# A change to a kernel

A Trainium2 kernel in raw Bass. Each change is traced through the code before it is run; then its result is given, and at the end why.

## The inputs

From the reference program:

~~~python
D_MODEL = 1024
BATCH = 1
SEQ = 256
DEPTH = 2
DEC_BATCH = 1
DEC_SEQ = 256
PAST_LEN = 128
HEAD_DIM = 64
N_Q_HEADS = 8
N_KV_HEADS = 2
Q_PER_KV = N_Q_HEADS // N_KV_HEADS
ATTN_WIDTH = N_Q_HEADS * HEAD_DIM
KV_WIDTH = N_KV_HEADS * HEAD_DIM
WINDOW = 128
ATTN_BLOCK = 128
KEY_SPAN = ATTN_BLOCK + 2 * WINDOW
ROPE_THETA = 10000.0
SSD_HEADS = 16
SSD_HEAD_DIM = 64
SSD_WIDTH = SSD_HEADS * SSD_HEAD_DIM
SSD_GROUPS = 2
SSD_HEADS_PER_GROUP = SSD_HEADS // SSD_GROUPS
SSD_STATE = 128
SSD_CONV = 5
SSD_CHUNK = 128
XBC_WIDTH = SSD_WIDTH + 2 * SSD_GROUPS * SSD_STATE
MIX_WIDTH = ATTN_WIDTH + SSD_WIDTH
IN_PROJ_WIDTH = ATTN_WIDTH + 2 * KV_WIDTH + SSD_WIDTH + XBC_WIDTH + 2 * SSD_HEADS
D_FF = 2816
FFN_CONV = 3
DEEPNORM_ALPHA = (2 * DEPTH) ** 0.25
DEEPNORM_BETA = (8 * DEPTH) ** -0.25
EPS = 1e-5
MASK_VALUE = -1e30
kernel_name = "hymba_style_bidir_ssd_swa_encoder"
_drawn_inputs = setup_inputs
def setup_inputs(seed: int = 0) -> dict:
    key = jax.random.key(seed)
    ks = jax.random.split(key, 24)
    f32 = jnp.float32
    nrm = lambda k, shape: jax.random.normal(k, shape, dtype=f32)
    dt0 = jnp.exp(jax.random.uniform(ks[9], (DEPTH, 2, SSD_HEADS), dtype=f32,
                                     minval=math.log(1e-3), maxval=math.log(1e-1)))
    return {
        "x_prompt": nrm(ks[0], (BATCH, SEQ, D_MODEL)),
        "x_sample": nrm(ks[1], (DEC_BATCH, DEC_SEQ, D_MODEL)),
        "ln_in_g": 1.0 + 0.02 * nrm(ks[2], (D_MODEL,)),
        "ln_in_b": 0.02 * nrm(ks[3], (D_MODEL,)),
        "w_in": nrm(ks[4], (DEPTH, D_MODEL, IN_PROJ_WIDTH)) * D_MODEL ** -0.5,
        "attn_sink": 0.5 * nrm(ks[5], (DEPTH, N_Q_HEADS)),
        "ssd_conv_w": nrm(ks[6], (DEPTH, SSD_CONV, XBC_WIDTH)) * SSD_CONV ** -0.5,
        "ssd_conv_b": 0.02 * nrm(ks[7], (DEPTH, XBC_WIDTH)),
        "ssd_a_log": jnp.log(jax.random.uniform(ks[8], (DEPTH, 2, SSD_HEADS), dtype=f32, minval=1.0, maxval=16.0)),
        "ssd_dt_bias": dt0 + jnp.log(-jnp.expm1(-dt0)),
        "ssd_d": 1.0 + 0.02 * nrm(ks[10], (DEPTH, SSD_HEADS)),
        "ssd_norm_g": 1.0 + 0.02 * nrm(ks[11], (DEPTH, SSD_WIDTH)),
        "w_out": nrm(ks[12], (DEPTH, MIX_WIDTH, D_MODEL)) * (MIX_WIDTH ** -0.5 * DEEPNORM_BETA),
        "ln1_g": 1.0 + 0.02 * nrm(ks[13], (DEPTH, D_MODEL)),
        "ln1_b": 0.02 * nrm(ks[14], (DEPTH, D_MODEL)),
        "w_up": nrm(ks[15], (DEPTH, D_MODEL, 2 * D_FF)) * D_MODEL ** -0.5,
        "ffn_conv_w": nrm(ks[16], (DEPTH, FFN_CONV, D_FF)) * FFN_CONV ** -0.5,
        "ffn_conv_b": 0.02 * nrm(ks[17], (DEPTH, D_FF)),
        "w_down": nrm(ks[18], (DEPTH, D_FF, D_MODEL)) * (D_FF ** -0.5 * DEEPNORM_BETA),
        "ln2_g": 1.0 + 0.02 * nrm(ks[19], (DEPTH, D_MODEL)),
        "ln2_b": 0.02 * nrm(ks[20], (DEPTH, D_MODEL)),
    }
def setup_inputs(seed=0):
    import zlib
    import numpy as np
    out = dict(_drawn_inputs(seed))
    spreads = {}
    factors = {'attn_sink': 8.0,
     'ssd_conv_b': 4.431,
     'ssd_d': 8.0,
     'ssd_norm_g': 6.741,
     'ffn_conv_b': 8.0}
    for name, (base, spread) in spreads.items():
        noise = np.random.default_rng([zlib.crc32(name.encode()), seed]).standard_normal(out[name].shape)
        drawn = base * np.exp(spread * noise) if base else spread * noise
        out[name] = __import__('jax').numpy.asarray(drawn.astype(out[name].dtype))
    for name, factor in factors.items():
        out[name] = (out[name] * factor).astype(out[name].dtype)
    return out
~~~

## The kernel

This version passes the check below. Parts that the changes do not touch are left out, as marked.

~~~python
from contextlib import ExitStack
import numpy as np
import concourse.bass as bass
from concourse import mybir
F32 = mybir.dt.float32
F32R = mybir.dt.float32r
ALU = mybir.AluOpType
ACT = mybir.ActivationFunctionType
AX_X = mybir.AxisListType.X
P = 128
DEPTH, D_MODEL, SEQ, NSEQ = 2, 1024, 256, 2
TOK = NSEQ * SEQ
BLK = 128
NBLK = TOK // BLK
HEAD = 64
QPK = 4
SSD_HEADS, SSD_WIDTH, STATE = 16, 1024, 128
HPG = 8
D_FF = 2816
CT = D_MODEL // P
FT = D_FF // P
ALPHA = (2 * DEPTH) ** 0.25
EPS = 1e-5
MASK = -1e30
SCALE = HEAD ** -0.5
U_DT = 0
U_K, U_V, U_Q = 1, 2, 3
U_CONV = 7
N_CONV = 12
U_Z = U_CONV + N_CONV
U_OUT = 27
N_OUT = 12
U_UP = U_OUT + N_OUT
U_DOWN = U_UP + 2 * FT
UNITS = U_DOWN + FT
RING = 3
assert UNITS % RING == 0 and U_UP % RING == 0
TURNS = UNITS // RING
PM = {}
PF = {}
def _columns(table, widths):
    at = 0
    for name, w in widths:
        table[name] = (at, at + w)
        at += w
    return at
PM_W = _columns(PM, [("conv_w", N_CONV * 5), ("conv_b", N_CONV), ("norm_g", CT), ("sink", 8),
                     ("a_log", 32), ("dt_bias", 32), ("d", SSD_HEADS)])
PF_W = _columns(PF, [("conv_w", FT * 3), ("conv_b", FT), ("ln1_g", CT), ("ln1_b", CT),
                     ("ln2_g", CT), ("ln2_b", CT)])
CN = {}
CN_W = _columns(CN, [("ident", P), ("avg", P), ("upper", P), ("lower", P), ("after", P),
                     ("before", P), ("rot", P), ("cos", SEQ), ("sin", SEQ), ("eps", 1),
                     ("ln_g", CT), ("ln_b", CT)])
SEGS = [(t, g, d) for g in range(2) for t in range(NBLK) for d in range(2)]
ATTN = [(t, g) for t in range(NBLK) for g in range(2)]
A0 = 8
SEG_SLOTS = {17: [0], 18: [1, 2], 19: [3], 20: [4, 5], 21: [6, 7], 22: [8, 9], 23: [10], 24: [11, 12],
             25: [13], 26: [14, 15]}
SEG_LAG = 2
def seg_steps(k, ahead=True):
# ... lines 62 to 66 left out
        out += [("SC", k)]
    n = k - SEG_LAG
    if n >= 0:
        m, d = divmod(n, 2)
        out += [("SD", n)]
        out += [("YO", m)] if d == 0 else [("YA", m)]
    return out
def mixer_schedule():
    steps = []
    for n in range(U_OUT):
        i = n - A0
        segs = SEG_SLOTS.get(n, [])
        steps += [("G", n), ("E", n)]
# ... lines 80 to 89 left out
        if n - 1 == U_V:
            steps += [("VT", 0)]
        if n - 1 == U_K:
            steps += [("ROT", 4)]
        if U_Q <= n - 1 < U_Q + 4:
            steps += [("ROT", n - 1 - U_Q)]
        j = n - 1 - U_CONV
        if j in (0, 1) or 4 <= j < N_CONV:
            steps += [("T", j)]
        if j == 4:
            steps += [("CB", 0)]
        if j == 5:
            steps += [("CB", 1)]
        steps += [("S", n + RING)]
        if 0 <= i < 8:
            steps += [("AX", i)]
        steps += [("F", n)]
        if 0 <= i < 8:
            steps += [("AD", i), ("AN", i)]
        if 0 <= i - 1 < 8:
            steps += [("AP", i - 1)]
        if n in (16, 21):
            m = 0 if n == 16 else 4
            steps += [("XD", m), ("XW", m), ("XW", m + 1), ("DS", m), ("XD", m + 1), ("DS", m + 1),
                      ("XW", m + 2), ("XW", m + 3)]
        if n in (19, 24):
            m = 2 if n == 19 else 6
            steps += [("XD", m), ("DS", m), ("XD", m + 1), ("DS", m + 1)]
        if n in (17, 22):
            m = 0 if n == 17 else 4
            steps += [("ST", m), ("ST", m + 1)]
        if n in (18, 23):
            m = 2 if n == 18 else 6
            steps += [("ST", m), ("ST", m + 1)]
# ... lines 124 to 146 left out
SCHED = mixer_schedule()
LINKS = 14 + 5 + 8 + 4 * 8 + 1
def trunk(nc, x_t, units, pm_d, pf_d, cn_d, y_t):
    ctx = ExitStack()
    with ctx:
        def sb(name, shape, dt=F32):
            return ctx.enter_context(nc.sbuf_tensor(name, shape, dt))
        def sem(name):
            return ctx.enter_context(nc.semaphore(name))
# ... lines 156 to 159 left out
        whi = sb("whi", [P, RING, 1024], F32R)
        wlo = sb("wlo", [P, RING, 1024], F32R)
        hhi = sb("hhi", [P, CT, TOK], F32R)
        hlo = sb("hlo", [P, CT, TOK], F32R)
        dt = sb("dt", [P, NBLK, 32])
        la = sb("la", [P, NBLK, 32])
        dec = sb("dec", [P, NBLK, 2, SSD_HEADS])
        dd = sb("dd", [P, NBLK, 2, SSD_HEADS])
        neg_a = sb("neg_a", [P, 32])
        ast = sb("ast", [P, 2, 6, QPK])
        big_i = sb("big_i", [P, P], F32R)
        cut = sb("cut", [P, 2, P], F32R)
        KB = 1024
        arena_h = sb("arena_h", [P, CT * TOK])
        arena = sb("arena", [P, 102 * KB // 4])
        base_h = nc.sbuf_base - 102 * KB - CT * TOK * 4
        base = nc.sbuf_base - 102 * KB
        def at(name, kb, shape, dtype=F32, start=None):
            return nc.alloc_sbuf_tensor_at(name, shape, dtype, offset=(base if start is None else start) + int(kb * KB))
        h = at("h", 0, [P, CT, TOK], start=base_h)
        zs = at("zs", 0, [P, CT, TOK], start=base_h)
        bc = at("bc", 0, [P, 4, TOK])
        ropet = at("ropet", 0, [P, TOK])
# ... lines 183 to 191 left out
        p_t = [at("p_t0", 38, [P, 2, 512]), at("p_t1", 4, [P, 2, 512], start=base_h)]
        cv = at("cv", 8, [P, 2, TOK], start=base_h)
        xsc = at("xsc", 12, [P, 2, TOK], start=base_h)
        ahi = at("ahi", 42, [P, N_OUT, TOK], F32R)
        alo = at("alo", 66, [P, N_OUT, TOK], F32R)
        xs_tm = at("xs_tm", 50, [P, NBLK, SSD_WIDTH])
        cb = at("cb", 74, [P, 2, 8, P])
        xd = at("xd", 82, [P, 2, 2, 512])
        seg_r = [at("seg_r0", 90, [P, HPG, P]), at("seg_r1", 38, [P, HPG, P])]
        sp = at("sp", 90, [P, 8, 128])
        seg_e = [at("seg_e0", 94, [P, HPG, P]), at("seg_e1", 98, [P, HPG, P]), at("seg_e2", 34, [P, HPG, P])]
        sq = at("sq", 0, [P, CT, TOK])
        pair = at("pair", 16, [P, 6, TOK])
        std = at("std", 98, [P, TOK])
        uhi = at("uhi", 0, [P, FT, TOK], F32R)
        ulo = at("ulo", 44, [P, FT, TOK], F32R)
        gcv = at("gcv", 88, [P, TOK])
        gsg = at("gsg", 90, [P, TOK])
        guf = at("guf", 92, [P, TOK])
        ps = ctx.enter_context(nc.psum_tensor("ps", [P, 8, 512], F32))
        def f(view):
            return view.bitcast(F32)
        def cst(name, lo=0, hi=None):
            a, b = CN[name]
            return cn[:, a + lo:(b if hi is None else a + hi)]
        def pmc(name, lo=0, hi=None):
            a, b = PM[name]
            return pm[:, a + lo:(b if hi is None else a + hi)]
# ... lines 220 to 223 left out
        raw_loaded = [sem(f"raw_loaded{k}") for k in range(RING)]
        unit_hi, unit_split, unit_used = sem("unit_hi"), sem("unit_split"), sem("unit_used")
        y_stored = sem("y_stored")
        link = sem("dve_link")
        dt_copied, dt_abs, dt_exp = sem("dt_copied"), sem("dt_abs"), sem("dt_exp")
        dtx_done, la_done, dec_done = sem("dtx_done"), sem("la_done"), sem("dec_done")
        dd_done = sem("dd_done")
        conv_center, conv_taps = sem("conv_center"), sem("conv_taps")
        conv_tanh, silu_done = sem("conv_tanh"), sem("silu_done")
        aux_full, t_evac, cb_done = sem("aux_full"), sem("t_evac"), sem("cb_done")
        proj_copied, rope_sin, rope_done = sem("proj_copied"), sem("rope_sin"), sem("rope_done")
        v_done, tanh_done, zs_done = sem("v_done"), sem("tanh_done"), sem("zs_done")
        xw_done, y_full, st_done, xd_done = sem("xw_done"), sem("y_full"), sem("st_done"), sem("xd_done")
        yd_done, r_done, seg_full = sem("yd_done"), sem("r_done"), sem("seg_full")
        exp_done, w_done, seg_used = sem("exp_done"), sem("w_done"), sem("seg_used")
        yo_done, ya_done, gated = sem("yo_done"), sem("ya_done"), sem("gated")
        as_const, as_full, as_max = sem("as_const"), sem("as_full"), sem("as_max")
        as_exp, as_den, as_norm = sem("as_exp"), sem("as_den"), sem("as_norm")
        pt0_done, pt1_done, ah_done, al_done = sem("pt0_done"), sem("pt1_done"), sem("ah_done"), sem("al_done")
        rms_sq, rms_mm, rms_std = sem("rms_sq"), sem("rms_mm"), sem("rms_std")
        ssd_normed, sh_done, sl_done = sem("ssd_normed"), sem("sh_done"), sem("sl_done")
        h_rebuilt, acc_done, res_done = sem("h_rebuilt"), sem("acc_done"), sem("res_done")
        ln_mean, ln_cent, ln_sq, ln_sqmm = sem("ln_mean"), sem("ln_cent"), sem("ln_sq"), sem("ln_sqmm")
        ln_rstd = sem("ln_rstd")
        pair_sum, pair_sq = sem("pair_sum"), sem("pair_sq")
# ... lines 249 to 254 left out
        aux_counted, y_counted = {}, {}
        def take(use, free, counted, key, releases, counts=True):
            use[key] = len(free)
            free.append(releases)
            if counts:
                counted[key] = len(counted) + 1
        n_t = 0
        for what, i in SCHED:
# ... lines 263 to 272 left out
                aux(("T", i), [(t_evac, 10, n_t)])
            elif what == "VT":
                aux(("VT", 0), [(v_done, 1, 1)])
            elif what == "ROT":
                aux(("ROT", i), [(rope_sin, 5, (i + 1) % 5 + 1)])
            elif what == "AP":
                yy(("AP", i, 0), [(pt0_done, 8, i + 1)])
                yy(("AP", i, 1), [(pt1_done, 8, i + 1)])
            elif what == "AV":
                aux(("AV", i), [(al_done, 8, i + 1)])
            elif what == "RS" and i == 0:
                aux(("RS", 0), [(rms_std, 1, 1)], False)
            elif what == "ST":
                aux(("ST", i), [(st_done, 8, i + 1)])
# ... lines 287 to 292 left out
        AUX_N, Y_N = len(aux_counted), len(y_counted)
        def aux_bank(key):
            return 6 + aux_use[key] % 2
        def y_bank(key):
            return 4 + y_use[key] % 2
        def wait_aux_free(eng, L, key):
            n = aux_use[key] - 2
            if n >= 0:
                for s, per, count in aux_free[n]:
                    eng.wait_ge(s, L * per + count)
        def wait_y_free(eng, L, key):
            n = y_use[key] - 2
            if n >= 0:
                for s, per, count in y_free[n]:
                    eng.wait_ge(s, L * per + count)
        def wait_aux_full(eng, L, key):
            eng.wait_ge(aux_full, L * AUX_N + aux_counted[key])
        def wait_y_full(eng, L, key):
            eng.wait_ge(y_full, L * Y_N + y_counted[key])
        ACC_ORDER = [4, 5, 6, 7, 0, 1, 2, 3]
        MEANS = [0, 1, 3, 2, 4]
        MEANS_AFTER = {4: 0, 6: 1}
        block = ctx.enter_context(nc.Block())
        @block.sync
        def _(sp_eng):
            for k in range(CT // 2):
                c = ACC_ORDER[2 * k]
                sp_eng.dma_start(h[:, c:c + 2, :], x_t[:, c:c + 2, :]).then_inc(x_loaded[c // 2], 16)
            sp_eng.wait_ge(x_loaded[ACC_ORDER[4] // 2], 16)
            for j in range(RING):
                sp_eng.dma_start(raw[:, j, :], units[j]).then_inc(raw_loaded[j], 16)
            with sp_eng.Fori(1, DEPTH * TURNS) as g:
                for j in range(RING):
                    sp_eng.wait_ge(unit_split, g * RING + (j - RING + 1))
                    sp_eng.dma_start(raw[:, j, :], units[g * RING + j]).then_inc(raw_loaded[j], 16)
            for j in range(RING):
                sp_eng.wait_ge(unit_split, (DEPTH * TURNS - 1) * RING + j + 1)
                sp_eng.dma_start(raw[:, j, :], units[j]).then_inc(raw_loaded[j], 16)
            for c in range(CT):
                sp_eng.wait_ge(y_ready, c + 1)
                sp_eng.dma_start(y_t[:, c, :], h[:, c, :]).then_inc(y_stored, 16)
            sp_eng.wait_ge(y_stored, CT * 16)
        @block.gpsimd
        def _(pool):
            def pair_sums(idx, res_count):
                for q in range(3):
                    if res_count is None:
                        pool.wait_ge(x_loaded[ACC_ORDER[2 * q] // 2], 16)
                    else:
                        pool.wait_ge(res_done, res_count + 2 * q + 2)
                    nc.gpsimd.tensor_tensor(pair[:, q, :], h[:, ACC_ORDER[2 * q], :], h[:, ACC_ORDER[2 * q + 1], :],
                                            ALU.add).then_inc(pair_sum, 1)
                for q in range(3):
                    pool.wait_ge(ln_sq, idx * CT + 2 * q + 2)
                    nc.gpsimd.tensor_tensor(pair[:, 3 + q, :], sq[:, 2 * q, :], sq[:, 2 * q + 1, :],
                                            ALU.add).then_inc(pair_sq, 1)
            pool.dma_start(cn[:], cn_d).then_inc(cn_loaded, 16)
            pair_sums(0, None)
            with pool.Fori(0, DEPTH) as L:
                pool.wait_ge(h_ready, (L * 2 + 1) * CT)
                pool.dma_start(pm[:], pm_d[L]).then_inc(pm_loaded, 16)
                pool.dma_start(pf[:], pf_d[L]).then_inc(pf_loaded, 16)
                pool.wait_ge(pm_loaded, L * 16 + 16)
                for what, i in SCHED:
                    if what == "AN":
                        pool.wait_ge(as_den, L * 8 + i + 1)
                        nc.gpsimd.tensor_tensor(sc[i % 2][:], sc[i % 2][:],
                                                ast[:, i % 2, 5, :].unsqueeze(2).broadcast_to((P, QPK, SEQ)),
                                                ALU.mult).then_inc(as_norm, 1)
                    elif what in ("XD", "XW", "DS"):
                        g, t = divmod(i, NBLK)
                        x = xs_tm[:, t, g * 512:(g + 1) * 512].rearrange("p (h c) -> p h c", c=HEAD)
                        scaled = (P, HPG, HEAD)
                        if i in (0, NBLK) and what == "XD":
                            pool.wait_ge(t_evac, L * 10 + 6 + 4 * g)
                            pool.wait_ge(dd_done, L + 1)
                        if what == "XD":
                            if i >= 2:
                                pool.wait_ge(seg_used, L * 16 + 2 * i - 2)
                            for d in range(2):
                                a0 = d * SSD_HEADS + g * HPG
# ... lines 374 to 376 left out
                        elif what == "XW":
                            if i == 0:
                                pool.wait_ge(as_full, L * 8 + 8)
                            if g == 1:
                                wait_aux_full(pool, L, ("ST", i - NBLK))
                            nc.gpsimd.tensor_tensor(xw[:, t, :].rearrange("p (h c) -> p h c", c=HEAD), x,
                                                    dd[:, t, t % 2, g * HPG:(g + 1) * HPG].unsqueeze(2).broadcast_to(scaled),
# ... lines 384 to 401 left out
        def _(act):
            A = nc.scalar.activation
            def split_hi(turn, slot, first=False):
                act.wait_ge(raw_loaded[slot], turn * 16 + 16)
                A(whi[:, slot, :], raw[:, slot, :], ACT.Copy).then_inc(unit_hi, 1)
            def split_next(L, n, more=0):
                act.wait_ge(unit_used, L * UNITS + n + 1 + more * RING)
                split_hi(L * TURNS + (n // RING + 1) + more, n % RING)
            def layer_norm(idx, bet, between=None):
                for c in range(CT):
                    act.wait_ge(ln_cent, idx * CT + c + 1)
                    A(sq[:, c, :], h[:, c, :], ACT.Square).then_inc(ln_sq, 1)
                if between:
                    between()
                act.wait_ge(ln_sqmm, idx + 1)
                A(std[:], ps[:, 5, :], ACT.Sqrt, bias=cst("eps")).then_inc(ln_std, 1)
                for c in range(CT):
                    act.wait_ge(ln_scaled, idx * CT + c + 1)
                    A(hhi[:, c, :], h[:, c, :], ACT.Identity, bias=bet[:, c:c + 1]).then_inc(ln_hi, 1)
# ... lines 421 to 424 left out
            def first_splits():
                for j in range(2):
                    split_hi(0, j)
            layer_norm(0, cst("ln_b"), first_splits)
            split_hi(0, 2)
            with act.Fori(0, DEPTH) as L:
                act.wait_ge(pm_loaded, L * 16 + 16)
                for what, i in SCHED:
# ... lines 433 to 455 left out
                    elif what == "SILU":
                        act.wait_ge(conv_taps, L * 4 * N_CONV + 4 * i + 4)
                        if i == 0:
                            act.wait_ge(rope_done, L * 5 + 5)
# ... lines 460 to 462 left out
                        A(dst, cv[:, i % 2, :], ACT.Tanh, scale=0.5).then_inc(conv_tanh, 1)
                    elif what == "SP":
                        act.wait_ge(dt_abs, L + 1)
                        A(sp[:, 2, :], sp[:, 1, :], ACT.Exp, scale=-1.0).then_inc(dt_exp, 1)
                        A(neg_a[:], pmc("a_log"), ACT.Exp).then_inc(dt_exp, 1)
                    elif what == "SM":
                        wait_aux_full(act, L, ("SM", 0))
                        A(dec[:].rearrange("p t d h -> p (t d h)"), ps[:, aux_bank(("SM", 0)), 0:128],
                          ACT.Exp).then_inc(dec_done, 1)
                    elif what == "T":
                        wait_aux_full(act, L, ("T", i))
                        dst = b_tm[:, :, i * P:(i + 1) * P] if i < 2 else xs_tm[:, :, (i - 4) * P:(i - 3) * P]
                        A(dst, ps[:, aux_bank(("T", i)), :].rearrange("p (t c) -> p t c", c=P),
                          ACT.Copy, scale=0.5).then_inc(t_evac, 1)
                    elif what == "VT":
                        wait_aux_full(act, L, ("VT", 0))
                        A(v_tm[:], ps[:, aux_bank(("VT", 0)), :].rearrange("p (t c) -> p t c", c=P),
                          ACT.Copy).then_inc(v_done, 1)
                    elif what == "ST":
                        t = i % NBLK
                        wait_aux_full(act, L, ("ST", i))
                        if i >= NBLK:
                            wait_y_full(act, L, ("YO", (i - NBLK) ^ 1))
                        A(st[:, t, :], ps[:, aux_bank(("ST", i)), :], ACT.Copy).then_inc(st_done, 1)
                    elif what == "SE":
                        act.wait_ge(seg_full, L * 16 + i + 1)
                        if i >= 3:
                            act.wait_ge(seg_used, L * 16 + i - 2)
                        A(seg_e[i % 3][:].rearrange("p h q -> p (h q)"),
                          ps[:, 2:4, :].rearrange("p b n -> p (b n)"), ACT.Exp).then_inc(exp_done, 1)
                    elif what == "AX":
                        act.wait_ge(as_max, L * 8 + i + 1)
                        if i >= 2:
                            wait_y_full(act, L, ("AP", i - 2, 1))
                        for j in range(QPK):
                            A(sc[i % 2][:, j, :], ps[:, 2 + j // 2, (j % 2) * SEQ:(j % 2 + 1) * SEQ], ACT.Exp, scale=SCALE,
                              bias=ast[:, i % 2, 1, j:j + 1], accum_out=ast[:, i % 2, 3, j:j + 1])
                        A(ast[:, i % 2, 4, :], ast[:, i % 2, 2, :], ACT.Exp).then_inc(as_exp, 1)
                    elif what == "AP":
                        wait_y_full(act, L, ("AP", i, 0))
                        if i >= 2:
                            wait_aux_full(act, L, ("AV", i - 2))
                        A(p_t[i % 2][:, 0, :], ps[:, y_bank(("AP", i, 0)), :], ACT.Copy).then_inc(pt0_done, 1)
                    elif what == "AV":
                        t, g = ATTN[i]
                        rows = slice(g * HEAD, (g + 1) * HEAD)
                        wait_aux_full(act, L, ("AV", i))
                        A(ahi[rows, 0:QPK, t * BLK:(t + 1) * BLK],
                          ps[rows, aux_bank(("AV", i)), :].rearrange("p (j q) -> p j q", q=BLK),
                          ACT.Copy).then_inc(ah_done, 1)
                    elif what == "RS":
                        act.wait_ge(gated, L * 8 + (4 if i < 4 else 8))
# ... lines 515 to 517 left out
                    elif what == "RMS":
                        act.wait_ge(rms_mm, L * CT + CT)
                        A(std[:], ps[:, aux_bank(("RS", 0)), :], ACT.Sqrt, bias=cst("eps")).then_inc(rms_std, 1)
                    elif what == "RN":
                        act.wait_ge(ssd_normed, L * CT + i + 1)
                        A(ahi[:, QPK + i, :], zs[:, i, :], ACT.Copy).then_inc(sh_done, 1)
                split_next(L, U_UP - 1)
                act.wait_ge(pf_loaded, L * 16 + 16)
# ... lines 526 to 554 left out
        def _(pe):
            mm = nc.tensor.matmul
            def three(out, slot, cols, xhi, xlo, start, stop):
                mm(out, whi[:, slot, cols], xhi, start=start, stop=False)
                mm(out, whi[:, slot, cols], xlo, start=False, stop=False)
                return mm(out, wlo[:, slot, cols], xhi, start=False, stop=stop)
            def by_columns(slot, bank):
                for c in range(CT):
                    last = three(ps[:, bank, :], slot, slice(c * P, (c + 1) * P), hhi[:, c, :], hlo[:, c, :],
                                 c == 0, c == CT - 1)
                last.then_inc(unit_used, 1)
            def first_units(norm):
                for c in range(CT):
                    pe.wait_ge(h_ready, norm * CT + c + 1)
                    for k in range(2):
                        last = three(ps[:, k, :], k, slice(c * P, (c + 1) * P), hhi[:, c, :], hlo[:, c, :],
                                     c == 0, c == CT - 1)
                        if c == CT - 1:
                            last.then_inc(unit_used, 1)
# ... lines 574 to 588 left out
            def mean(idx, q, res_count):
                if q < 3:
                    pe.wait_ge(pair_sum, idx * 3 + q + 1)
                    x = pair[:, q, :]
                else:
# ... lines 594 to 600 left out
                    if res_count is not None:
                        pe.wait_ge(res_done, res_count + 2)
                last = mm(ps[:, 4, :], cst("avg"), x, start=(q == MEANS[0]), stop=(q == MEANS[-1]))
                if q == MEANS[-1]:
                    last.then_inc(ln_mean, 1)
            def squares(idx):
                for q in range(5):
                    if q < 3:
                        pe.wait_ge(pair_sq, idx * 3 + q + 1)
                        x = pair[:, 3 + q, :]
                    else:
                        pe.wait_ge(ln_sq, idx * CT + CT - 4 + q)
                        x = sq[:, CT - 5 + q, :]
                    last = mm(ps[:, 5, :], cst("avg"), x, start=(q == 0), stop=(q == 4))
                last.then_inc(ln_sqmm, 1)
            pe.wait_ge(cn_loaded, 16)
            for q in MEANS:
                mean(0, q, None)
            squares(0)
            with pe.Fori(0, DEPTH) as L:
                for what, i in SCHED:
# ... lines 622 to 626 left out
                    elif what == "G" and i < U_OUT:
                        if i == 2:
                            pe.wait_ge(dt_copied, L + 1)
                        elif U_CONV <= i - 2 < U_Z:
                            pe.wait_ge(conv_taps, L * 4 * N_CONV + 4 * (i - 2 - U_CONV) + 4)
                        elif U_K <= i - 2 < U_CONV:
                            pe.wait_ge(proj_copied, L * 6 + i - 2 - U_K + 1)
# ... lines 634 to 693 left out
                    elif what == "ROT":
                        pe.wait_ge(proj_copied, L * 6 + (1 if i == 4 else 3 + i))
                        wait_aux_free(pe, L, (what, i))
                        mm(ps[:, aux_bank((what, i)), :], cst("rot"), qk[:, i, :], start=True,
                           stop=True).then_inc(aux_full, 1)
                    elif what == "ST":
                        g, t = divmod(i, NBLK)
                        pe.wait_ge(xw_done, L * 8 + i + 1)
                        wait_aux_free(pe, L, (what, i))
                        mm(ps[:, aux_bank((what, i)), :], b_tm[:, t, g * STATE:(g + 1) * STATE],
                           xw[:, t, :], start=True, stop=True).then_inc(aux_full, 1)
                    elif what == "YO":
                        g, t = divmod(i, NBLK)
                        pe.wait_ge(st_done, L * 8 + (i ^ 1) + 1)
                        wait_y_free(pe, L, (what, i))
                        mm(ps[:, y_bank((what, i)), :], bc[:, 2 + g, t * BLK:(t + 1) * BLK],
                           st[:, t ^ 1, :], start=True, stop=True).then_inc(y_full, 1)
                    elif what == "SB":
                        t, g, d = SEGS[i]
                        pe.wait_ge(r_done, L * 16 + i + 1)
                        if i >= 1:
                            pe.wait_ge(exp_done, L * 16 + i)
                        else:
                            pe.wait_ge(as_exp, L * 8 + 8)
                        for n in range(2):
                            last = mm(ps[:, 2 + n, :], cst("after" if d == 0 else "before"),
                                      seg_r[i % 2][:, 4 * n:4 * n + 4, :].rearrange("p h q -> p (h q)"), start=True, stop=True)
                        last.then_inc(seg_full, 1)
                    elif what == "SD":
                        t, g, d = SEGS[i]
                        m = i // 2
                        pe.wait_ge(xd_done, L * 16 + 2 * m + 2)
                        pe.wait_ge(w_done, L * 16 + i + 1)
# ... lines 727 to 771 left out
                                last = nc.tensor.transpose(ps[:, y_bank((what, i, kt)), j * BLK:(j + 1) * BLK],
                                                           sc[i % 2][:, j, kt * P:(kt + 1) * P], ident)
                            last.then_inc(y_full, 1)
                    elif what == "AV":
                        t, g = ATTN[i]
                        pe.wait_ge(v_done, L + 1)
                        pe.wait_ge(pt0_done, L * 8 + i + 1)
                        pe.wait_ge(pt1_done, L * 8 + i + 1)
                        wait_aux_free(pe, L, (what, i))
                        for kt in range(2):
                            last = mm(ps[g * HEAD:(g + 1) * HEAD, aux_bank((what, i)), :],
                                      v_tm[:, (t // 2) * 2 + kt, g * HEAD:(g + 1) * HEAD], p_t[i % 2][:, kt, :],
                                      start=(kt == 0), stop=(kt == 1))
                        last.then_inc(aux_full, 1)
# ... lines 786 to 794 left out
                def glu(I, p):
                    k = I * RING + p
                    pe.wait_ge(glu_done, L * FT + k + 1)
                    for half in range(2):
                        n = U_UP + 2 * p + half
                        pe.wait_ge(unit_split, L * UNITS + I * 2 * RING + (n + 1))
                        by_columns(n % RING, 2 * (p % RING) + half)
# ... lines 802 to 804 left out
                def down(k, n, start=False, residuals=None):
                    pe.wait_ge(unit_split, L * UNITS + k + (U_DOWN + 1))
                    pe.wait_ge(glu_ready, L * FT + k + 1)
                    if start:
                        pe.wait_ge(glu_done, L * FT + FT + RING)
                    if isinstance(k, int):
                        xhi, xlo = uhi[:, k, :], ulo[:, k, :]
                    else:
                        xhi = uhi[:, bass.ds(k, 1), :].rearrange("p a n -> p (a n)")
                        xlo = ulo[:, bass.ds(k, 1), :].rearrange("p a n -> p (a n)")
                    by_rows((U_DOWN + n) % RING, xhi, xlo, start, residuals, norm=L * 2 + 2)
# ... lines 816 to 823 left out
        def _(dve):
            V = nc.vector
            def split_lo(slot, count):
                dve.wait_ge(unit_hi, count)
                V.tensor_tensor(wlo[:, slot, :], raw[:, slot, :], f(whi[:, slot, :]), ALU.subtract).then_inc(unit_split, 1)
            def split_next(L, n, more=0):
                split_lo(n % RING, L * UNITS + (n + RING + 1) + more * RING)
            def residual(L, first, acc, rebuilt):
                for n, c in enumerate(ACC_ORDER):
                    if n < CT - 1:
                        dve.wait_ge(acc_done, acc + n + 1)
                    else:
                        dve.wait_ge(unit_used, first)
                    dve.wait_ge(rebuilt, L * CT + c + 1)
                    V.scalar_tensor_tensor(out=h[:, c, :], in0=h[:, c, :], scalar=ALPHA, in1=ps[:, c, :],
                                           op0=ALU.mult, op1=ALU.add).then_inc(res_done, 1)
            def low(idx, c, bet):
                dve.wait_ge(ln_hi, idx * CT + c + 1)
                V.scalar_tensor_tensor(out=hlo[:, c, :], in0=h[:, c, :], scalar=bet[:, c:c + 1],
                                       in1=f(hhi[:, c, :]), op0=ALU.add, op1=ALU.subtract).then_inc(h_ready, 1)
# ... lines 844 to 860 left out
            def first_splits():
                for j in range(2):
                    split_lo(j, j + 1)
# ... lines 864 to 867 left out
            with dve.Fori(0, DEPTH) as L:
                count = [0]
                def chain(ins):
                    count[0] += 1
                    ins.then_inc(link, 1)
                    dve.wait_ge(link, L * LINKS + count[0])
                dve.wait_ge(pm_loaded, L * 16 + 16)
                for what, i in SCHED:
# ... lines 876 to 904 left out
                    elif what == "SP":
# ... lines 906 to 924 left out
                        chain(V.scalar_tensor_tensor(out=dt[:].rearrange("p t c -> p (t c)"), in0=PL, scalar=2.0,
                                                     in1=MX, op0=ALU.mult, op1=ALU.add))
                        V.scalar_tensor_tensor(out=la[:], in0=dt[:], scalar=-1.0,
                                               in1=neg_a[:].unsqueeze(1).broadcast_to((P, NBLK, 32)),
                                               op0=ALU.mult, op1=ALU.mult).then_inc(la_done, 1)
                    elif what == "SM":
                        dve.wait_ge(dec_done, L + 1)
                        V.tensor_tensor(dd[:].rearrange("p t d h -> p (t d h)"), dt[:].rearrange("p t c -> p (t c)"),
                                        dec[:].rearrange("p t d h -> p (t d h)"), ALU.mult).then_inc(dd_done, 1)
                    elif what == "CB":
                        wait_aux_full(dve, L, (what, i))
                        src = ps[:, aux_bank((what, i)), :].rearrange("p (n q) -> p n q", q=P)
                        for d, m in enumerate(("upper", "lower")):
# ... lines 938 to 940 left out
                    elif what == "ROT":
# ... lines 942 to 946 left out
                        if n:
                            dve.wait_ge(rope_done, L * 5 + n)
                        V.tensor_tensor(tt, r, cst("sin").unsqueeze(1).broadcast_to((P, NSEQ, SEQ)), ALU.mult).then_inc(rope_sin, 1)
                        chain(V.tensor_tensor(x, x, cst("cos").unsqueeze(1).broadcast_to((P, NSEQ, SEQ)), ALU.mult))
                        dve.wait_ge(rope_sin, L * 5 + n + 1)
                        V.tensor_tensor(qk[:, i, :], qk[:, i, :], ropet[:], ALU.add).then_inc(rope_done, 1)
                    elif what == "SA":
                        t, g, d = SEGS[i]
                        if i == 1:
                            wait_aux_full(dve, L, ("AV", 7))
                        if i >= 2:
                            dve.wait_ge(seg_full, L * 16 + i - 1)
                        a0 = d * SSD_HEADS + g * HPG
                        V.tensor_tensor(seg_r[i % 2][:], cst("upper" if d == 0 else "lower").unsqueeze(1).broadcast_to((P, HPG, P)),
                                        la[:, t, a0:a0 + HPG].unsqueeze(2).broadcast_to((P, HPG, P)),
                                        ALU.mult).then_inc(r_done, 1)
                    elif what == "SC":
                        t, g, d = SEGS[i]
                        dve.wait_ge(exp_done, L * 16 + i + 1)
                        if i == 0:
                            dve.wait_ge(cb_done, L * 4 + 4)
# ... lines 968 to 994 left out
                    elif what == "AM":
# ... lines 996 to 1001 left out
                        chain(V.tensor_scalar(minus, top, -1.0, None, ALU.mult))
                        V.tensor_tensor(sink_in, sink, top, ALU.subtract).then_inc(as_max, 1)
                    elif what == "AD":
                        dve.wait_ge(as_exp, L * 8 + i + 1)
                        if i >= 2:
                            dve.wait_ge(as_norm, L * 8 + i - 1)
                        den = ast[:, i % 2, 5, :]
                        chain(V.tensor_tensor(den, ast[:, i % 2, 3, :], ast[:, i % 2, 4, :], ALU.add))
                        V.reciprocal(den, den).then_inc(as_den, 1)
                    elif what == "AP":
                        wait_y_full(dve, L, (what, i, 1))
                        if i >= 2:
                            wait_aux_full(dve, L, ("AV", i - 2))
                        V.tensor_copy(p_t[i % 2][:, 1, :], ps[:, y_bank((what, i, 1)), :]).then_inc(pt1_done, 1)
                    elif what == "AV":
                        t, g = ATTN[i]
                        rows = slice(g * HEAD, (g + 1) * HEAD)
                        dve.wait_ge(ah_done, L * 8 + i + 1)
                        V.tensor_tensor(alo[rows, 0:QPK, t * BLK:(t + 1) * BLK],
                                        ps[rows, aux_bank((what, i)), :].rearrange("p (j q) -> p j q", q=BLK),
                                        f(ahi[rows, 0:QPK, t * BLK:(t + 1) * BLK]), ALU.subtract).then_inc(al_done, 1)
                    elif what == "RMS":
                        dve.wait_ge(rms_std, L + 1)
# ... lines 1025 to 1091 left out
    def by_columns(w):
        n = w.shape[1] // P
        return w.reshape(CT, P, n, P).transpose(2, 1, 0, 3).reshape(n, P, D_MODEL)
    def channels(v):
        return v.reshape(-1, P).T
    def everywhere(v):
        return np.broadcast_to(v.reshape(1, -1), (P, v.size))
# ... lines 1099 to 1134 left out
def kernel(**inputs):
# ... lines 1136 to 1139 left out
    for name, a in lay_out(**{k: np.asarray(v) for k, v in inputs.items()}).items():
        a = np.ascontiguousarray(a)
        arrays[f"in_{name}"] = a
        args.append(nc.dram_tensor(f"in_{name}", a.shape, mybir.dt.from_np(a.dtype), kind="ExternalInput").ap())
    y_t = nc.dram_tensor("out_y", (P, CT, TOK), F32, kind="ExternalOutput").ap()
# ... lines 1145 to 1149 left out
~~~

## The check

Each version is built for the chip and then run in the instruction-level simulator with its race detector on. The run must end, and the outputs must be finite and agree with the reference within bounds. A version can fail by a data race, a semaphore race, a deadlock, NaN or inf, wrong values, a read of memory that it has not written, or a refusal by the build. The simulator fills memory that was never written with NaN and refuses most reads of bytes that still belong to an earlier tile.

## Change 1, to the kernel above

~~~diff
--- before.py
+++ after.py
@@ -70,6 +70,8 @@
         m, d = divmod(n, 2)
         out += [("SD", n)]
         out += [("YO", m)] if d == 0 else [("YA", m)]
+    if k % 2 and 2 <= (k + 1) // 2 < 8:
+        out += [("XD", (k + 1) // 2), ("DS", (k + 1) // 2)]
     return out
 def mixer_schedule():
     steps = []
@@ -93,13 +95,6 @@
             steps += [("ROT", 4)]
         if U_Q <= n - 1 < U_Q + 4:
             steps += [("ROT", n - 1 - U_Q)]
-        j = n - 1 - U_CONV
-        if j in (0, 1) or 4 <= j < N_CONV:
-            steps += [("T", j)]
-        if j == 4:
-            steps += [("CB", 0)]
-        if j == 5:
-            steps += [("CB", 1)]
         steps += [("S", n + RING)]
         if 0 <= i < 8:
             steps += [("AX", i)]
@@ -108,13 +103,18 @@
             steps += [("AD", i), ("AN", i)]
         if 0 <= i - 1 < 8:
             steps += [("AP", i - 1)]
-        if n in (16, 21):
-            m = 0 if n == 16 else 4
-            steps += [("XD", m), ("XW", m), ("XW", m + 1), ("DS", m), ("XD", m + 1), ("DS", m + 1),
-                      ("XW", m + 2), ("XW", m + 3)]
-        if n in (19, 24):
-            m = 2 if n == 19 else 6
-            steps += [("XD", m), ("DS", m), ("XD", m + 1), ("DS", m + 1)]
+        j = n - 1 - U_CONV
+        if j in (0, 1) or 4 <= j < N_CONV:
+            steps += [("T", j)]
+        if j == 4:
+            steps += [("CB", 0)]
+        if j == 5:
+            steps += [("CB", 1)]
+        if n == 16:
+            steps += [("XD", 0), ("XW", 0), ("XW", 1), ("XD", 1), ("DS", 0), ("DS", 1), ("XW", 2), ("XW", 3)]
+        if n in (20, 21):
+            m = 4 if n == 20 else 6
+            steps += [("XW", m), ("XW", m + 1)]
         if n in (17, 22):
             m = 0 if n == 17 else 4
             steps += [("ST", m), ("ST", m + 1)]
@@ -163,6 +163,8 @@
         hlo = sb("hlo", [P, CT, TOK], F32R)
         dt = sb("dt", [P, NBLK, 32])
         la = sb("la", [P, NBLK, 32])
+        la_hi = sb("la_hi", [P, NBLK, 32], F32R)
+        la_lo = sb("la_lo", [P, NBLK, 32], F32R)
         dec = sb("dec", [P, NBLK, 2, SSD_HEADS])
         dd = sb("dd", [P, NBLK, 2, SSD_HEADS])
         neg_a = sb("neg_a", [P, 32])
@@ -170,10 +172,11 @@
         big_i = sb("big_i", [P, P], F32R)
         cut = sb("cut", [P, 2, P], F32R)
         KB = 1024
+        ARENA_KB = 110
         arena_h = sb("arena_h", [P, CT * TOK])
-        arena = sb("arena", [P, 102 * KB // 4])
-        base_h = nc.sbuf_base - 102 * KB - CT * TOK * 4
-        base = nc.sbuf_base - 102 * KB
+        arena = sb("arena", [P, ARENA_KB * KB // 4])
+        base_h = nc.sbuf_base - ARENA_KB * KB - CT * TOK * 4
+        base = nc.sbuf_base - ARENA_KB * KB
         def at(name, kb, shape, dtype=F32, start=None):
             return nc.alloc_sbuf_tensor_at(name, shape, dtype, offset=(base if start is None else start) + int(kb * KB))
         h = at("h", 0, [P, CT, TOK], start=base_h)
@@ -197,11 +200,12 @@
         xs_tm = at("xs_tm", 50, [P, NBLK, SSD_WIDTH])
         cb = at("cb", 74, [P, 2, 8, P])
         xd = at("xd", 82, [P, 2, 2, 512])
-        seg_r = [at("seg_r0", 90, [P, HPG, P]), at("seg_r1", 38, [P, HPG, P])]
+        seg_hi = [at("seg_hi0", 90, [P, HPG, P], F32R), at("seg_hi1", 38, [P, HPG, P], F32R)]
+        seg_lo = [at("seg_lo0", 102, [P, HPG, P], F32R), at("seg_lo1", 106, [P, HPG, P], F32R)]
         sp = at("sp", 90, [P, 8, 128])
         seg_e = [at("seg_e0", 94, [P, HPG, P]), at("seg_e1", 98, [P, HPG, P]), at("seg_e2", 34, [P, HPG, P])]
         sq = at("sq", 0, [P, CT, TOK])
-        pair = at("pair", 16, [P, 6, TOK])
+        pair = at("pair", 16, [P, 5, TOK])
         std = at("std", 98, [P, TOK])
         uhi = at("uhi", 0, [P, FT, TOK], F32R)
         ulo = at("ulo", 44, [P, FT, TOK], F32R)
@@ -227,7 +231,7 @@
         link = sem("dve_link")
         dt_copied, dt_abs, dt_exp = sem("dt_copied"), sem("dt_abs"), sem("dt_exp")
         dtx_done, la_done, dec_done = sem("dtx_done"), sem("la_done"), sem("dec_done")
-        dd_done = sem("dd_done")
+        dd_done, la_high, la_split, r_low = sem("dd_done"), sem("la_high"), sem("la_split"), sem("r_low")
         conv_center, conv_taps = sem("conv_center"), sem("conv_taps")
         conv_tanh, silu_done = sem("conv_tanh"), sem("silu_done")
         aux_full, t_evac, cb_done = sem("aux_full"), sem("t_evac"), sem("cb_done")
@@ -239,7 +243,7 @@
         yo_done, ya_done, gated = sem("yo_done"), sem("ya_done"), sem("gated")
         as_const, as_full, as_max = sem("as_const"), sem("as_full"), sem("as_max")
         as_exp, as_den, as_norm = sem("as_exp"), sem("as_den"), sem("as_norm")
-        pt0_done, pt1_done, ah_done, al_done = sem("pt0_done"), sem("pt1_done"), sem("ah_done"), sem("al_done")
+        pt_done, ah_done, al_done = sem("pt_done"), sem("ah_done"), sem("al_done")
         rms_sq, rms_mm, rms_std = sem("rms_sq"), sem("rms_mm"), sem("rms_std")
         ssd_normed, sh_done, sl_done = sem("ssd_normed"), sem("sh_done"), sem("sl_done")
         h_rebuilt, acc_done, res_done = sem("h_rebuilt"), sem("acc_done"), sem("res_done")
@@ -276,8 +280,8 @@
             elif what == "ROT":
                 aux(("ROT", i), [(rope_sin, 5, (i + 1) % 5 + 1)])
             elif what == "AP":
-                yy(("AP", i, 0), [(pt0_done, 8, i + 1)])
-                yy(("AP", i, 1), [(pt1_done, 8, i + 1)])
+                yy(("AP", i, 0), [(pt_done, 8, i + 1)])
+                yy(("AP", i, 1), [(pt_done, 8, i + 1)])
             elif what == "AV":
                 aux(("AV", i), [(al_done, 8, i + 1)])
             elif what == "RS" and i == 0:
@@ -312,6 +316,7 @@
         ACC_ORDER = [4, 5, 6, 7, 0, 1, 2, 3]
         MEANS = [0, 1, 3, 2, 4]
         MEANS_AFTER = {4: 0, 6: 1}
+        SQUARES = [("tile", 0), ("tile", 1), ("pair", 0), ("pair", 1), ("tile", 6), ("tile", 7)]
         block = ctx.enter_context(nc.Block())
         @block.sync
         def _(sp_eng):
@@ -342,9 +347,9 @@
                         pool.wait_ge(res_done, res_count + 2 * q + 2)
                     nc.gpsimd.tensor_tensor(pair[:, q, :], h[:, ACC_ORDER[2 * q], :], h[:, ACC_ORDER[2 * q + 1], :],
                                             ALU.add).then_inc(pair_sum, 1)
-                for q in range(3):
-                    pool.wait_ge(ln_sq, idx * CT + 2 * q + 2)
-                    nc.gpsimd.tensor_tensor(pair[:, 3 + q, :], sq[:, 2 * q, :], sq[:, 2 * q + 1, :],
+                for q in range(2):
+                    pool.wait_ge(ln_sq, idx * CT + 2 * q + 4)
+                    nc.gpsimd.tensor_tensor(pair[:, 3 + q, :], sq[:, 2 * q + 2, :], sq[:, 2 * q + 3, :],
                                             ALU.add).then_inc(pair_sq, 1)
             pool.dma_start(cn[:], cn_d).then_inc(cn_loaded, 16)
             pair_sums(0, None)
@@ -359,6 +364,17 @@
                         nc.gpsimd.tensor_tensor(sc[i % 2][:], sc[i % 2][:],
                                                 ast[:, i % 2, 5, :].unsqueeze(2).broadcast_to((P, QPK, SEQ)),
                                                 ALU.mult).then_inc(as_norm, 1)
+                    elif what == "SA":
+                        t, g, d = SEGS[i]
+                        if i == 0:
+                            pool.wait_ge(la_split, L + 1)
+                        if i >= 2:
+                            pool.wait_ge(seg_full, L * 16 + i - 1)
+                        a0 = d * SSD_HEADS + g * HPG
+                        nc.gpsimd.tensor_tensor(seg_lo[i % 2][:],
+                                                cst("upper" if d == 0 else "lower").unsqueeze(1).broadcast_to((P, HPG, P)),
+                                                f(la_lo[:, t, a0:a0 + HPG]).unsqueeze(2).broadcast_to((P, HPG, P)),
+                                                ALU.mult).then_inc(r_low, 1)
                     elif what in ("XD", "XW", "DS"):
                         g, t = divmod(i, NBLK)
                         x = xs_tm[:, t, g * 512:(g + 1) * 512].rearrange("p (h c) -> p h c", c=HEAD)
@@ -466,6 +482,8 @@
                         A(sp[:, 2, :], sp[:, 1, :], ACT.Exp, scale=-1.0).then_inc(dt_exp, 1)
                         A(neg_a[:], pmc("a_log"), ACT.Exp).then_inc(dt_exp, 1)
                     elif what == "SM":
+                        act.wait_ge(la_done, L + 1)
+                        A(la_hi[:], la[:], ACT.Copy).then_inc(la_high, 1)
                         wait_aux_full(act, L, ("SM", 0))
                         A(dec[:].rearrange("p t d h -> p (t d h)"), ps[:, aux_bank(("SM", 0)), 0:128],
                           ACT.Exp).then_inc(dec_done, 1)
@@ -499,10 +517,11 @@
                               bias=ast[:, i % 2, 1, j:j + 1], accum_out=ast[:, i % 2, 3, j:j + 1])
                         A(ast[:, i % 2, 4, :], ast[:, i % 2, 2, :], ACT.Exp).then_inc(as_exp, 1)
                     elif what == "AP":
-                        wait_y_full(act, L, ("AP", i, 0))
+                        wait_y_full(act, L, ("AP", i, 1))
                         if i >= 2:
                             wait_aux_full(act, L, ("AV", i - 2))
-                        A(p_t[i % 2][:, 0, :], ps[:, y_bank(("AP", i, 0)), :], ACT.Copy).then_inc(pt0_done, 1)
+                        assert y_bank(("AP", i, 0)) == 4
+                        A(p_t[i % 2][:], ps[:, 4:6, :], ACT.Copy).then_inc(pt_done, 1)
                     elif what == "AV":
                         t, g = ATTN[i]
                         rows = slice(g * HEAD, (g + 1) * HEAD)
@@ -604,14 +623,14 @@
                 if q == MEANS[-1]:
                     last.then_inc(ln_mean, 1)
             def squares(idx):
-                for q in range(5):
-                    if q < 3:
-                        pe.wait_ge(pair_sq, idx * 3 + q + 1)
-                        x = pair[:, 3 + q, :]
+                for q, (what, n) in enumerate(SQUARES):
+                    if what == "pair":
+                        pe.wait_ge(pair_sq, idx * 2 + n + 1)
+                        x = pair[:, 3 + n, :]
                     else:
-                        pe.wait_ge(ln_sq, idx * CT + CT - 4 + q)
-                        x = sq[:, CT - 5 + q, :]
-                    last = mm(ps[:, 5, :], cst("avg"), x, start=(q == 0), stop=(q == 4))
+                        pe.wait_ge(ln_sq, idx * CT + n + 1)
+                        x = sq[:, n, :]
+                    last = mm(ps[:, 5, :], cst("avg"), x, start=(q == 0), stop=(q == len(SQUARES) - 1))
                 last.then_inc(ln_sqmm, 1)
             pe.wait_ge(cn_loaded, 16)
             for q in MEANS:
@@ -711,13 +730,16 @@
                     elif what == "SB":
                         t, g, d = SEGS[i]
                         pe.wait_ge(r_done, L * 16 + i + 1)
+                        pe.wait_ge(r_low, L * 16 + i + 1)
                         if i >= 1:
                             pe.wait_ge(exp_done, L * 16 + i)
                         else:
                             pe.wait_ge(as_exp, L * 8 + 8)
                         for n in range(2):
-                            last = mm(ps[:, 2 + n, :], cst("after" if d == 0 else "before"),
-                                      seg_r[i % 2][:, 4 * n:4 * n + 4, :].rearrange("p h q -> p (h q)"), start=True, stop=True)
+                            for part in (seg_hi, seg_lo):
+                                last = mm(ps[:, 2 + n, :], cut[:, 1 - d, :],
+                                          part[i % 2][:, 4 * n:4 * n + 4, :].rearrange("p h q -> p (h q)"),
+                                          start=(part is seg_hi), stop=(part is seg_lo))
                         last.then_inc(seg_full, 1)
                     elif what == "SD":
                         t, g, d = SEGS[i]
@@ -775,8 +797,7 @@
                     elif what == "AV":
                         t, g = ATTN[i]
                         pe.wait_ge(v_done, L + 1)
-                        pe.wait_ge(pt0_done, L * 8 + i + 1)
-                        pe.wait_ge(pt1_done, L * 8 + i + 1)
+                        pe.wait_ge(pt_done, L * 8 + i + 1)
                         wait_aux_free(pe, L, (what, i))
                         for kt in range(2):
                             last = mm(ps[g * HEAD:(g + 1) * HEAD, aux_bank((what, i)), :],
@@ -928,6 +949,8 @@
                                                in1=neg_a[:].unsqueeze(1).broadcast_to((P, NBLK, 32)),
                                                op0=ALU.mult, op1=ALU.mult).then_inc(la_done, 1)
                     elif what == "SM":
+                        dve.wait_ge(la_high, L + 1)
+                        V.tensor_tensor(la_lo[:], la[:], f(la_hi[:]), ALU.subtract).then_inc(la_split, 1)
                         dve.wait_ge(dec_done, L + 1)
                         V.tensor_tensor(dd[:].rearrange("p t d h -> p (t d h)"), dt[:].rearrange("p t c -> p (t c)"),
                                         dec[:].rearrange("p t d h -> p (t d h)"), ALU.mult).then_inc(dd_done, 1)
@@ -957,8 +980,8 @@
                         if i >= 2:
                             dve.wait_ge(seg_full, L * 16 + i - 1)
                         a0 = d * SSD_HEADS + g * HPG
-                        V.tensor_tensor(seg_r[i % 2][:], cst("upper" if d == 0 else "lower").unsqueeze(1).broadcast_to((P, HPG, P)),
-                                        la[:, t, a0:a0 + HPG].unsqueeze(2).broadcast_to((P, HPG, P)),
+                        V.tensor_tensor(seg_hi[i % 2][:], cst("upper" if d == 0 else "lower").unsqueeze(1).broadcast_to((P, HPG, P)),
+                                        f(la_hi[:, t, a0:a0 + HPG]).unsqueeze(2).broadcast_to((P, HPG, P)),
                                         ALU.mult).then_inc(r_done, 1)
                     elif what == "SC":
                         t, g, d = SEGS[i]
@@ -1008,11 +1031,6 @@
                         den = ast[:, i % 2, 5, :]
                         chain(V.tensor_tensor(den, ast[:, i % 2, 3, :], ast[:, i % 2, 4, :], ALU.add))
                         V.reciprocal(den, den).then_inc(as_den, 1)
-                    elif what == "AP":
-                        wait_y_full(dve, L, (what, i, 1))
-                        if i >= 2:
-                            wait_aux_full(dve, L, ("AV", i - 2))
-                        V.tensor_copy(p_t[i % 2][:, 1, :], ps[:, y_bank((what, i, 1)), :]).then_inc(pt1_done, 1)
                     elif what == "AV":
                         t, g = ATTN[i]
                         rows = slice(g * HEAD, (g + 1) * HEAD)
~~~

### Trace

**Step 1. Hunks in order.**
- `seg_steps`: for odd k, appends XD and DS of m=(k+1)//2, m = 2..7.
- `mixer_schedule`: T and CB move behind AP. The n==16 list is reordered. XW 4,5 go to n==20 and XW 6,7 to n==21. The XD/DS pairs at 19, 21 and 24 go.
- SBUF: new `la_hi`, `la_lo`; arena 102 to 110 KiB; `seg_r` becomes `seg_hi` and `seg_lo` (102, 106 KiB); `pair` has five tiles.
- Semaphores: `la_high`, `la_split` and `r_low` are new; `pt_done` replaces `pt0_done` and `pt1_done`.
- Norm squares: two Pool pairs and four single tiles.
- Pool: an SA branch writes `seg_lo`.
- ACT: SM writes `la_hi`; AP copies banks 4 and 5 together.
- PE: SB does hi and lo products with `cut`; AV waits `pt_done`.
- DVE: SM writes `la_lo`; SA writes `seg_hi`; the AP branch goes.

**Step 2. Space.** In bytes: `whi`+`wlo` 24576, `hhi`+`hlo` 32768, `arena_h` 16384, arena 112640, dt/la/la_hi/la_lo/dec/dd 3072, neg_a 128, ast 192, big_i 512, cut 1024. The left-out declarations would be `raw` 12288 (assuming fp32, RING x 1024), `cn` 1425x4=5700, `pm` 672, `pf` 480. The sum is 210436, against about 208 KiB usable by the Trainium skill's SBUF page. About 2.5 KiB remains, so it fits on that reading. `seg_lo` ends at 110 KiB, inside the arena, and no printed view reaches past 102 KiB otherwise.

**Step 3. Squares.** q=0: Pool waits `idx*CT + 4` and reads sq 2,3. q=1: it waits +6 and reads sq 4,5. They write pair 3 and 4, the last legal index. PE sums tiles 0,1, pairs (2,3),(4,5), tiles 6,7, each tile behind `ln_sq >= idx*CT+n+1` and each pair behind `idx*2+n+1`. All eight are covered once; start is q=0 and stop q=5.

**Step 4. Is `la` split before use?** DVE signals `la_done`; ACT waits it, writes `la_hi`, signals `la_high`; DVE waits that, writes `la_lo`, signals `la_split`. ACT needs nothing from DVE's SM, so there is no cycle. Pool SA 0 waits `la_split, L + 1`. In trip L=1, DVE's overwrite of `la_lo` follows its SC 15, which waited `exp_done` 16; that follows SE 15, `seg_full` 16 and `r_low` 16, so Pool's old reads are over. DVE's `seg_hi` reads `la_hi` after its own `la_high` wait.

**Step 5. SB.** `seg_hi` and `seg_lo` slots i%2 are refilled only after `seg_full >= 16L+i-1`, that is SB i-2. SB waits both `r_done` and `r_low`. Both operands are F32R; each bank opens with hi and closes with lo. GpSimd touches SBUF only. `seg_hi1` at 38 KiB overlays `p_t0`; DVE's SA 1 waits aux_full of AV 7, after AV 6 on PE. `cut`'s contents are in left-out lines; `1 - d` would need cut[1]=after and cut[0]=before, which an attention edge mask would also use, but the print cannot show it.

**Step 6. AP.** For i=0 the uses are 0 and 1, banks 4 and 5; two per i keeps this, and the assert guards it. ACT waits y_full of ("AP", i, 1), the later transposes on an in-order PE. Both bank uses release on `pt_done` i+1. The slot is freed by AV i-2. `p_t1` half 1 overlays h tile 3, formerly written by DVE. ACT's y_full wait comes after `first_units`, which waited every `h_ready`, so DVE's reads of h are finished. The removed DVE waits do not expose `ast` either: AD i-2 took `as_exp` before AM i.

**Step 7. Moved XD.** XD m waits `seg_used >= 16L+2m-2`. For m=2 at k=3 that is 2: SD 0 and SD 1, both appended by k=3. For m=7 at k=13 it is 12: SD 11, at k=13. SD 2m comes at k=2m+2, after XD m at k=2m-1. Neither needs a later Pool step, so no cycle appears from XD. DS bodies are left out; if DS overwrites `xs_tm`, each XW m still precedes DS m: XW 2,3 at n=16, XW 4,5 at n=20 against XD/DS 4 at k=7 (n=21), XW 6,7 at 21 against k=11 and 13.

**Step 8. Who orders XW 4 after the evacuation of `xs_tm`?** The only printed Pool wait on it is
`if i in (0, NBLK) and what == "XD": pool.wait_ge(t_evac, L * 10 + 6 + 4 * g)`.
Before the change, Pool's n=21 list began XD 4, so it waited `t_evac` 10 before XW 4..7. Now XW 4,5 sit at n=20 and XD 4 at k=7, n=21. Thus XW 4 issues before Pool has waited for more than `t_evac` 6.
XW 4 reads `xs_tm[:, 0, 512:1024]`. T 8..11 write those columns, T j writing (j-4)*128 onward; T 11 writes 896..1023. T j runs at n = j+8, so T 11 is at n=19, and its write is ACT's `A(dst, ps[...], ACT.Copy, scale=0.5).then_inc(t_evac, 1)`.

**Step 9. Does another wait carry it?** XW 4 waits `wait_aux_full(pool, L, ("ST", 0))`. ST 0 is scheduled at n=17, before T 11's transpose, so this count does not include T 11. Even a count that ended with T 11's transpose would show PE's work, not ACT's copy. XW 7's ST 3 is at n=18, also earlier.

Pool's other waits are in SA and XD. `seg_full` i-1 means SB i-2, which waited `exp_done` i-2, that is SE i-3. XD 2 (k=3) brings SD 1, hence SE 1. The position of seg steps inside a slot is left out, so each is tried.
- Segments late in the slot: before XW 4 Pool has passed at most k=3. SA 4 brings SE 1, and SA 5 would bring SE 2, in slot 18. ACT's T 11 is later.
- One early, one late: k=4 is also passed. SA 5 brings SB 3, hence SE 2. Still slot 18.
- All early: XD 3 brings SD 3, hence SC 3 and SE 3 of n=19, but SE 3 then precedes T 11 on ACT, since T follows AP in the slot.

An SA two segments ahead with a mixed placement could bring an SE 3 that follows T 11; one ahead is what the odd `ahead` argument suggests, though those lines are unseen.

**Step 10. Correction on extent.** T 8, 9, 10 may well be covered by SE of slots 17 and 18; the exposed write is T 11's, in columns 896..1023. One unordered pair suffices. ACT and Pool have separate streams, and nothing printed makes ACT's copy complete first.

**Step 11. Weighing.** Space, squares, splits, AP and PSUM groups close. The remaining fault is a lost wait: XW 4..7 on Pool were guarded by XD 4's `t_evac` wait, which now follows them. The race detector is expected to report ACT's write of `xs_tm` for T 11 against Pool's XW 4 read. The doubt is an indirect order through unseen schedule lines.

Verdict before the run: it fails with a data race (chance of passing: 22 in 100).

### Result

The version failed with a data race.

~~~text
RaceCondition: Single-core race (core 0)
READ(xs_tm_69) without proper synchronization with prior op WRITE(xs_tm_69) which is Activation instruction #153, but this READ is only synchronized with Activation instructions through #150.
Prior Instruction I-1044 : ACT Activation wait:S[aux_full]>=R[Activation_tmp_1041] out=[dt.float32@xs_tm_69_set+896:[[4096, 128], [1024, 4], [1, 128]]] in=[dt.float32@ps_set+3584:[[4096, 128], [1, 512]], 0, 0.5, 0] func=ActivationFunctionType.Copy  update:S[t_evac]++1
Current Instruction I-286 :  PL TensorTensor wait:S[aux_full]>=R[Pool_tmp_283] out=[dt.float32@xw_57_set:[[2048, 128], [1, 512]]] in=[dt.float32@xs_tm_69_set+512:[[4096, 128], [1, 512]], dt.float32@dd_set+8:[[128, 128], [1, 8], [0, 64]]] op=AluOpType.mult  update:S[xw_done]++1
~~~

## Trying a fix

Step 8 found this: the write at xs_tm+896 is T 11's copy (Activation #153), and the read at +512 with dd+8 is XW 4, ordered only through #150. XW 4 must itself wait for `t_evac` ten; XW 5 to 7 follow it on Pool.

~~~diff
--- before.py
+++ after.py
@@ -396,4 +396,6 @@
                             if g == 1:
                                 wait_aux_full(pool, L, ("ST", i - NBLK))
+                            if i == NBLK:
+                                pool.wait_ge(t_evac, L * 10 + 10)
                             nc.gpsimd.tensor_tensor(xw[:, t, :].rearrange("p (h c) -> p h c", c=HEAD), x,
                                                     dd[:, t, t % 2, g * HPG:(g + 1) * HPG].unsqueeze(2).broadcast_to(scaled),
~~~

T 0, 1 and 4 to 11 make ten `t_evac` increments per layer, so the count includes T 11's copy before XW 4 reads. T 11 stands in slot 19 and XW 4 in slot 20, so the wait points backwards and should close no cycle. The later of the moved XD and DS steps and of the split SB products lie behind the first fault, and left-out DS and SD lines may still hide another. Chance of passing: 77 in 100.

The patched version passed the check.

The run confirms that the added wait removes the reported race and brings no deadlock; the patched version was not run on a chip. It cures the fault: XW 4 reads columns 512..1023, which T 8 to T 11 write, so a count of ten is what it needs. The earlier slot for XW 4 and 5 stays; only an overlap that was unsafe goes. XD 4's own wait for ten now repeats it harmlessly.

## Why change 1 failed

The deciding rule is the check's own: a read must be synchronized with the prior write. Before the change, XD 4 opened Pool's list at n=21, and its wait covered XW 4..7 by stream order alone. The Trainium skill's architecture page says engines run in parallel and meet only through semaphores, so a chip could read those columns before they are written (not run).

The trace in hindsight. The verdict of failure was right. Step 8 decided it and step 10 named the exposed write; these two hold.

The recount agrees: T 0, 1 and 4..7 make 6, T 8..11 bring it to 10, and the space sum is 210436 bytes.

Step 9 is false where it says that Pool's other waits are in SA and XD: AN waits for `as_den` and XW 0 for `as_full`, and the left-out DS lines may hold more. The two printed waits stand in slots up to 16 and do not touch the verdict. Its all-early case is incomplete: if SB 5 stands before SD 3 on PE, SB 5's wait for `exp_done` also brings SE 4 of slot 20, which follows T 11. Step 9 rested on left-out lines of `seg_steps` and `mixer_schedule`; the run settles that no indirect wait covered T 11. Step 10's guess that T 8..10 are covered is borne out: ACT's copies for ST 2 and ST 3 stand between T 10 and T 11, so T 10 is at most #150, and the message gives the read as synchronized through #150. By which wait it is covered is not printed. Step 2 assumed the type of `raw`, and step 5 left the contents of `cut` open; the patched version, which touches neither, shows for the simulator that the layout fits and that `cut` serves.

Step 11 says that XD 4's wait now follows all of XW 4..7. The print shows this for XW 4 and 5 only, since the place of k=7 against XW 6 and 7 within slot 21 is left out.

To carry over. When a reordering of a schedule moves steps that share one engine's stream, find each wait tied to a particular step and check that every access that relied on it still comes after that step or is covered by another wait.
